# A change to a kernel

A Trainium2 kernel in raw Bass. Each change is traced through the code before it is run; then its result is given, and at the end why.

## The inputs

From the reference program:

~~~python
D_MODEL = 1024
BATCH = 1
SEQ = 256
DEPTH = 1
CONV_WIDTH = 512
CONV_K = 3
N_HEADS = 8
HEAD_DIM = 64
V_DIM = 2 * HEAD_DIM
ATTN_QK = N_HEADS * 2 * HEAD_DIM
ATTN_V = N_HEADS * V_DIM
Q_BLOCK = 128
N_BUCKETS = 32
MAX_DISTANCE = 128
N_EXPERTS = 32
TOP_K = 4
D_EXPERT = D_MODEL
SWIGLU_ALPHA = 1.702
SWIGLU_LIMIT = 7.0
MOE_BLOCK = 256
D_IN = 3 * CONV_WIDTH + 2 * ATTN_QK + ATTN_V + 2 * D_MODEL
EPS = 1e-6
kernel_name = "hybrid_conv_diffattn_moe_adaln_block"
_drawn_inputs = setup_inputs
def setup_inputs(seed: int = 0) -> dict:
    key = jax.random.key(seed)
    ks = jax.random.split(key, 32)
    f32 = jnp.float32
    L = DEPTH
    def nrm(k, shape, scale):
        return jax.random.normal(k, shape, f32) * scale
    return {
        'x': nrm(ks[0], (BATCH, SEQ, D_MODEL), 1.0),
        'c': nrm(ks[1], (BATCH, D_MODEL), 1.0),
        'w_ada': nrm(ks[2], (L, D_MODEL, 6 * D_MODEL), 0.5 * D_MODEL ** -0.5),
        'b_ada': nrm(ks[3], (L, 6 * D_MODEL), 0.02),
        'norm1_g': 1.0 + nrm(ks[4], (L, D_MODEL), 0.02),
        'norm2_g': 1.0 + nrm(ks[5], (L, D_MODEL), 0.02),
        'w_in': nrm(ks[6], (L, D_MODEL, D_IN), D_MODEL ** -0.5),
        'conv_w': nrm(ks[7], (L, CONV_K, CONV_WIDTH), CONV_K ** -0.5),
        'conv_b': nrm(ks[8], (L, CONV_WIDTH), 0.02),
        'w_out_conv': nrm(ks[9], (L, CONV_WIDTH, D_MODEL), CONV_WIDTH ** -0.5),
        'lambda_q1': nrm(ks[10], (L, HEAD_DIM), 0.1),
        'lambda_k1': nrm(ks[11], (L, HEAD_DIM), 0.1),
        'lambda_q2': nrm(ks[12], (L, HEAD_DIM), 0.1),
        'lambda_k2': nrm(ks[13], (L, HEAD_DIM), 0.1),
        'subln_g': 1.0 + nrm(ks[14], (L, V_DIM), 0.02),
        'w_o_attn': nrm(ks[15], (L, ATTN_V, D_MODEL), ATTN_V ** -0.5),
        'w_merge': nrm(ks[16], (L, D_MODEL, D_MODEL), D_MODEL ** -0.5),
        'w_router': nrm(ks[17], (L, D_MODEL, N_EXPERTS), D_MODEL ** -0.5),
        'b_router': nrm(ks[18], (L, N_EXPERTS), 0.01),
        'w_gate_up': nrm(ks[19], (L, N_EXPERTS, D_MODEL, 2 * D_EXPERT), D_MODEL ** -0.5),
        'b_gate_up': nrm(ks[20], (L, N_EXPERTS, 2 * D_EXPERT), 0.02),
        'w_down': nrm(ks[21], (L, N_EXPERTS, D_EXPERT, D_MODEL), D_EXPERT ** -0.5),
        'b_down': nrm(ks[22], (L, N_EXPERTS, D_MODEL), 0.02),
        'rel_bias_table': nrm(ks[23], (N_BUCKETS, N_HEADS), 0.5),
        'normf_g': 1.0 + nrm(ks[24], (D_MODEL,), 0.02),
    }
def setup_inputs(seed=0):
    import zlib
    import numpy as np
    out = dict(_drawn_inputs(seed))
    spreads = {}
    factors = {'norm1_g': 4.313,
     'norm2_g': 27.712,
     'conv_b': 57.152,
     'lambda_q1': 200.0,
     'lambda_q2': 200.0,
     'subln_g': 179.748,
     'b_router': 56.64,
     'b_gate_up': 64.0,
     'b_down': 200.0,
     'normf_g': 24.77,
     'lambda_k2': 6.813,
     'rel_bias_table': 7.046}
    for name, (base, spread) in spreads.items():
        noise = np.random.default_rng([zlib.crc32(name.encode()), seed]).standard_normal(out[name].shape)
        drawn = base * np.exp(spread * noise) if base else spread * noise
        out[name] = __import__('jax').numpy.asarray(drawn.astype(out[name].dtype))
    for name, factor in factors.items():
        out[name] = (out[name] * factor).astype(out[name].dtype)
    return out
~~~

## The kernel

This version passes the check below. Parts that the changes do not touch are left out, as marked.

~~~python
import math
from contextlib import ExitStack
import numpy as np
import concourse.bass as bass
from concourse import mybir
F32 = mybir.dt.float32
F32R = mybir.dt.float32r
I32 = mybir.dt.int32
ALU = mybir.AluOpType
ACT = mybir.ActivationFunctionType
AX = mybir.AxisListType.X
P = 128
D = 1024
S = 256
KD = D // P
# ... lines 16 to 33 left out
SLOT = 2048
# ... lines 35 to 39 left out
LAST_PIECES = [((0, 4), (4, 6), (6, 8)), ((0, 2), (2, 4), (4, 6), (6, 7), (7, 8))]
V_G1, V_CB, V_CW, V_SUB, V_C = 0, 8, 12, 24, 25
NVEC = 33
K_OF = [slice(0, 2), slice(2, 4), slice(4, 8)]
FOURS = [slice(k, 4 * P, 4) for k in range(4)]
M_SH1, M_SC1, M_SH2, M_SC2 = 0, 8, 24, 32
C_ID, C_TRI, C_ONE, C_IOTA, C_THR, C_PAIR, C_FOUR, C_QUAD = 0, 128, 256, 384, 448, 452, 454, 455
NCONST = 455 + 32
NSMALL = 1300
Q0, K0, V0, Q1, K1, V1, CB, CC, CU, GA0, GA1, GB0, GB1, OC0, OC1, WO0, WO1, MG0, MG1 = range(19)
PANEL_COL = {CB: 0, CC: 512, CU: 1024, Q0: 1536, Q1: 2048, K0: 2560, K1: 3072, V0: 3584, V1: 4096,
             GA0: 4608, GA1: 5120, GB0: 5632, GB1: 6144}
CHUNKS = [(p, j) for j in range(2) for p in (Q0, K0, V0)]
# ... lines 53 to 62 stand in the diff
    if _n in ADA_AT:
        STREAM.append(ADA_AT[_n])
STAGE, WIDE, WIDE_UNTIL = 3, 5, 16
BUFFER, BEFORE, USES = {}, {}, {}
_last = {}
_uses = {b: 0 for b in range(WIDE)}
_wide = True
# ... lines 70 to 77 stand in the diff
    BUFFER[_n], USES[_n] = _b, _uses[_b]
BIAS_AFTER = 2
STAGE_ORDER = sorted(range(STAGE), key=lambda b: _last[b])
STAGE_LAST = [STREAM[_last[b]][1] for b in STAGE_ORDER]
AFTER = {7: [("att", 0)], 8: [("att", 1)], 9: [("att", 2)], 10: [("att", 3)], 11: [("att", 4)], 12: [("att", 5)],
         13: [("att", 6)], 14: [("att", 7)], 15: [("att", 8)], 16: [("att", 9)], 17: [("att", 10)],
# ... lines 84 to 90 stand in the diff
        self.eng, self.sem, self.n, self.base = eng, sem, 0, None
    def value(self):
        return self.n if self.base is None else self.base + self.n
    def done(self, ins):
        self.n += 1
        return ins.then_inc(self.sem, 1)
    def wait(self):
        self.eng.wait_ge(self.sem, self.value())
def dap(ap, offset, dims):
    return bass.AP(tensor=ap.tensor, offset=ap.offset + offset, ap=dims)
def backward(ap, blocks):
    dims = [list(ap.ap[0])]
    if blocks > T:
        dims.append([T * P, blocks // T])
    return bass.AP(tensor=ap.tensor, offset=ap.offset + P - 1, ap=dims + [[P, T], [-1, P]])
def block_kernel(nc, x, c, w_ada, b_ada, norm1_g, norm2_g, w_in, conv_w, conv_b, w_out_conv,
# ... lines 107 to 109 left out
    with ExitStack() as ctx:
# ... lines 111 to 119 left out
        def sem(name):
            return ctx.enter_context(nc.semaphore(name))
        x_sb = sb("x_sb", T * D)[:, :].rearrange("p (t n) -> p t n", t=T)
        o_xn = region(2048)
        r_xn = at("r_xn", o_xn, 2048)
# ... lines 125 to 132 left out
        r_gb = at("r_gb", o_gb, 2048)
# ... lines 134 to 138 left out
        in_order = [region(SLOT) for _ in range(STAGE)]
        o_stage = [in_order[STAGE_ORDER.index(b)] for b in range(STAGE)]
# ... lines 141 to 164 left out
        xn = r_xn[:, :].rearrange("p (t n) -> p t n", t=T)
# ... lines 166 to 175 left out
        gb = r_gate[:, 2048:4096].rearrange("p (k n) -> p k n", k=KD)
        bada = r_bada[:, :].rearrange("p (b n) -> p b n", b=4)
        mod_q = [r_work[:, 512 * q:512 * q + 512] for q in range(2)]
        mod = [*mod_q, *(bada[:, b, :] for b in range(1, 4))]
        bT = r_conv[:, 0:1024].rearrange("p (k n) -> p k n", k=KC)
        cT = r_conv[:, 1024:2048].rearrange("p (k n) -> p k n", k=KC)
        bgu = r_cu[:, 1032:1544]
        cu = r_cu[:, 0:1032].rearrange("p (k n) -> p k n", k=KC)
        hot = r_conv[0:NB, 128:512]
        g_sb = r_conv[0:H, 512:896]
        rows = r_conv[0:NVEC, 896:1024]
        cs32 = r_cu[:, 1288:1544].rearrange("p (k n) -> p k n", k=KD)
        lam_rows = r_conv[0:1, 1280:1536].rearrange("p (a n) -> p a n", a=4)
# ... lines 189 to 195 stand in the diff
        attn = r_work[:, 768:1152]
        pT = r_work[:, 1152:1536]
        o_n = r_work[:, 1536:1792].rearrange("p (t n) -> p t n", t=T)
        junk = r_work[:, 1792:2048]
        xg = r_work[:, 0:512].rearrange("p (k n) -> p k n", k=KD)
        g_rows = r_cu[:, 512:1024]
        y2 = r_work[:, 512:1024]
        st = [r_work[:, 1536:1792], r_work[:, 1152:1408]]
        wp = r_work[:, 1792:2048].rearrange("p (t n) -> p t n", t=T)
        g_hot = r_work[:, 2048:2176].rearrange("p (t n) -> p t n", t=T)
        sel = [r_work[:, 2176:2240], r_work[:, 1408:1472]]
        aT = r_work[:, 2240:2752].rearrange("p (c n) -> p c n", c=4)
        aT_last = r_work[:, 0:512].rearrange("p (c n) -> p c n", c=4)
        ident = cst[:, C_ID:C_ID + 128]
        tri = cst[:, C_TRI:C_TRI + 128]
        ones = cst[:, C_ONE:C_ONE + 128]
# ... lines 212 to 247 left out
        ntop = piece(T)
        wsum = piece(T)
        cntm = piece(1)
        over = piece(4)
        last_f = piece(1)
        scrap = piece(3)
        junk2 = r_cu[:, 0:512]
        last_pair = at("last_pair", region(8), 2, I32)
        ps = ctx.enter_context(nc.psum_tensor("ps", [P, 8, 512], F32))
        scratch = nc.dram_tensor("bias_rows", (H, 384), F32, kind="Internal").ap()
        first_landed = [sem(f"first{n}_landed") for n in range(KD)]
        stage_landed = [sem(f"stage{n}_landed") for n in range(WIDE)]
        block_landed = [sem(f"block{n}_landed") for n in range((NSLOT + TWICE) // 2)]
# ... lines 261 to 267 stand in the diff
        ada_h_landed, bada_cleared = sem("ada_h_landed"), sem("bada_cleared")
        bias_in, bias_out, bias_back = sem("bias_in"), sem("bias_out"), sem("bias_back")
        wr_landed, late_landed, nf_landed = sem("wr_landed"), sem("late_landed"), sem("nf_landed")
        vec_turned, vec_ready = sem("vec_turned"), sem("vec_ready")
        c_ready, lam_landed, lam_exp, lam_ready, lam_out = (sem("c_ready"), sem("lam_landed"), sem("lam_exp"),
                                                          sem("lam_ready"), sem("lam_out"))
        csig_ready = sem("csig_ready")
        g_made, g_ready, bias_whole = sem("g_made"), sem("g_ready"), sem("bias_whole")
        sumsq, xn_ready, x_turned = sem("sumsq"), sem("xn_ready"), sem("x_turned")
        xT_act, xT_dve = sem("xT_act"), sem("xT_dve")
        mod_ready, mod_turned, modT_ready = sem("mod_ready"), sem("mod_turned"), sem("modT_ready")
        gate_rows, gates_ready, a1_ready = sem("gate_rows"), sem("gates_ready"), sem("a1_ready")
        half_done, hi_ready, lo_ready = sem("half_done"), sem("hi_ready"), sem("lo_ready")
# ... lines 281 to 311 left out
        def wait_up(eng, j, m, parity, last):
            if last:
                eng.wait_ge(last_landed[TWICE * parity + j], 16)
            elif j % 2 == 0:
                eng.wait_ge(block_landed[slot(j, parity) // 2], 32 * m + 32)
        def wait_down(eng, j, i):
            eng.wait_ge(down_landed[j - TWICE], 16 * i + 16)
        def front_chunk(n):
            halves = BUFFER[n] in (BUFFER[0], BUFFER[1])
            return stage[BUFFER[n]], stage_landed[BUFFER[n]], 16 * USES[n] + 16 * halves
        def wait_chunk(eng, what):
            _, landed, value = front_chunk(STREAM.index(what))
            eng.wait_ge(landed, value)
        def wait_front_used(eng, what):
# ... lines 326 to 332 stand in the diff
            eng.wait_ge(half_done, 2 * LAST_CHUNK[p] + h + 1)
        def panel_bank(p, h):
            return 2 * p + h if p in (Q0, K0, V0) else h
        def wait_evacuated(eng, p, h):
            eng.wait_ge(bank_free[h], p + 1)
        win = w_in[0].rearrange("(k p) n -> p k n", p=P)
        x_dram = x[0].rearrange("(t p) n -> t p n", p=P)
        out_dram = out[0].rearrange("(t p) n -> t p n", p=P)
        def front_source(what, half=0):
            if what[0] == "ada":
                _, b, k = what
                return w_ada[0, P * k:P * k + P, SLOT * b:SLOT * b + SLOT]
            p, j = CHUNKS[what[1]]
            if what[1] < 2:
                first = win[:, 2 * what[1] + half, PANEL_COL[Q0]:PANEL_COL[Q0] + 512]
# ... lines 348 to 356 left out
        def _(sp):
            def load_slot(j, e, parity, last=False):
# ... lines 359 to 361 left out
                elif last:
# ... lines 363 to 365 left out
                if j < UP_SLOTS:
                    d = 4 * P * (j // 2)
                    src = w_gate_up[0, e, d:d + 4 * P, :].rearrange("(p h k) n -> p h (k n)", h=2, k=2)[:, j % 2, :]
                else:
                    d = (j - UP_SLOTS) * 4 * P
                    src = w_down[0, e, d:d + 4 * P, :].rearrange("(p k) n -> p (k n)", k=4)
                sp.dma_start(expert[n][:, :], src).then_inc(landed, 16)
            def load_block(b, e, parity):
                d = 4 * P * b
                src = w_gate_up[0, e, d:d + 4 * P, :].rearrange("(p k) n -> p (k n)", k=4)
                n = slot(2 * b, parity) // 2
                sp.dma_start(blocks[n][:, :], src).then_inc(block_landed[n], 32)
# ... lines 378 to 380 left out
            def ada_quarter(q):
                for c in range(2):
                    n = 2 * q + c
                    for j in range(4):
                        row = P * (4 * c + j)
                        src = w_ada[0, row:row + P, 0:SLOT].rearrange("p (g q n) -> p g q n", g=2, q=4)[:, :, q, :]
                        dst = ada_first[n][:, 512 * j:512 * j + 512].rearrange("p (g n) -> p g n", g=2)
                        sp.dma_start(dst, src).then_inc(first_landed[n], 16)
# ... lines 389 to 396 left out
            def ada_half():
                for c in range(4):
                    n = 4 + c
                    if n >= 5:
                        sp.wait_ge(ada_used, n - 4)
                    for j in range(2):
                        row = P * (2 * c + j)
                        src = w_ada[0, row:row + P, 0:SLOT].rearrange("p (g h n) -> p g h n", g=2, h=2)[:, :, 1, :]
                        dst = ada_first[n][:, 1024 * j:1024 * j + 1024].rearrange("p (g n) -> p g n", g=2)
                        sp.dma_start(dst, src).then_inc(first_landed[n], 16)
# ... lines 407 to 411 left out
            for n, what in enumerate(STREAM):
                if what == ("w", 1):
# ... lines 414 to 416 left out
                if what == ("w", 3):
                    ada_half()
                buf, landed, _ = front_chunk(n)
                if BEFORE[n] is not None:
                    wait_front_used(sp, STREAM[BEFORE[n]])
                if what[0] == "ada":
                    dst = buf[:, :]
                elif what[1] < 2:
                    dst = buf[:, 1024:2048].rearrange("p (q n) -> p q n", q=2)
                    sp.dma_start(buf[:, 0:1024].rearrange("p (q n) -> p q n", q=2),
                                 front_source(what)).then_inc(landed, 16)
                else:
                    dst = buf[:, :].rearrange("p (k n) -> p k n", k=4)
# ... lines 430 to 436 stand in the diff
                    sp.wait_ge(scores_read, H)
                    sp.wait_ge(conv_lo, 1)
                elif early == 1:
                    wait_product(sp, OC1, 1)
                    wait_evacuated(sp, OC1, 1)
                    sp.wait_ge(gates_ready, 2)
                if early is not None:
                    load_slot(early, 0, 0)
            for n in REST:
                if n == 6:
                    wait_product(sp, WO1, 1)
                elif n == 3:
                    sp.wait_ge(m_lo, 4)
                elif n == 4:
                    sp.wait_ge(m_ready, 4)
                    sp.wait_ge(lo_ready, STAGE_LAST[0] + 1)
                elif n == 5:
                    sp.wait_ge(lo_ready, STAGE_LAST[2] + 1)
                elif n == 7:
# ... lines 456 to 495 left out
            def last_down(p):
                for n, (first, end) in enumerate(LAST_PIECES[p]):
# ... lines 498 to 504 left out
                    src = rows_of.rearrange("(p k) n -> p (k n)", k=4)[:, cols]
                    dst = expert[UP_SLOTS + j if p == 0 else j]
                    sp.dma_start(dst[:, cols], src).then_inc(piece_landed[p][n], 16)
# ... lines 508 to 522 left out
        def _(pool):
            own = Steps(pool, pool_step)
            def root(dst, src, n, t=0):
                w = slice(t, t + src.shape[1])
                own.done(nc.gpsimd.tensor_scalar(padded[:, w], src, 1.0 / n, EPS, ALU.mult, ALU.add))
                own.wait()
                return nc.gpsimd.tensor_tensor(dst, padded[:, w], minus_half[:, w], ALU.pow)
            def root_of_halves(t):
                own.done(nc.gpsimd.tensor_tensor(stat[:, 4 + t:5 + t], stat[:, 4 + t:5 + t], stat[:, 6 + t:7 + t],
                                                 ALU.add))
                own.wait()
                return root(stat[:, 2 + t:3 + t], stat[:, 4 + t:5 + t], D, t)
            nc.gpsimd.memset(r_work[:, 0:1024], 0.0).then_inc(bada_cleared, 1)
            nc.gpsimd.memset(r_bada[:, 512:2048], 0.0).then_inc(bada_cleared, 1)
            own.done(nc.gpsimd.memset(minus_half, -0.5))
            pool.wait_ge(sumsq, 2)
            root(stat[:, 2:4], stat[:, 0:2], D).then_inc(r_x_ready, 1)
# ... lines 540 to 546 stand in the diff
                root(ors, oss, VD).then_inc(r_o_ready, 1)
            pool.wait_ge(pT_ready, H)
            pool.wait_ge(o_ready, H)
            nc.gpsimd.memset(y2, 0.0).then_inc(zeroed, 1)
            pool.wait_ge(osq_done, H)
            nc.gpsimd.memset(wp, 0.0).then_inc(zeroed, 1)
            for t in range(T):
                pool.wait_ge(x1_sumsq, T + t + 1)
                root_of_halves(t).then_inc(r_x1_ready, 1)
            for t in range(T):
                pool.wait_ge(fin_sumsq, t + 1)
                root(stat[:, 2 + t:3 + t], stat[:, 4 + t:5 + t], D, t).then_inc(r_fin_made, 1)
        @block.tensor
        def _(pe):
            pe.wait_ge(rows_landed, 16 * 6)
            pe.transpose(ps[:, 7, 0:NVEC], rows, ident[0:NVEC, 0:NVEC]).then_inc(vec_turned, 1)
            def turn_x():
                for t in range(T):
                    pe.wait_ge(xn_ready, t + 1)
                    for k in range(KD):
                        m = pe.transpose(ps[:, 2 + k // 2, (k % 2) * S + t * P:(k % 2) * S + t * P + P],
                                         xn[:, t, k * P:k * P + P], ident)
                m.then_inc(x_turned, 1)
            def bias_rows():
                pe.wait_ge(bias_in, 32)
                pe.wait_ge(modT_ready, 2)
                pe.matmul(ps[0:H, 7, 128:512], table, hot, start=True, stop=True).then_inc(g_made, 1)
# ... lines 574 to 593 stand in the diff
                if c == 0 and q == 0:
                    pe.wait_ge(c_ready, 1)
                elif c == 0:
                    pe.wait_ge(mod_ready, 1)
                pe.wait_ge(first_landed[2 * q + c], 64)
                for r in range(4):
                    m = pe.matmul(ps[32 * r:32 * r + 32, 6, :], cs32[:, 4 * c + r, :],
                                  ada_first[2 * q + c][:, 512 * r:512 * r + 512], start=(c == 0), stop=(c == 1))
                m.then_inc(ada_used, 1)
            def ada_half_chunk(c):
                if c == 0:
                    pe.wait_ge(mod_ready, 2)
                pe.wait_ge(first_landed[4 + c], 32)
                for r in range(4):
                    m = pe.matmul(ps[32 * r:32 * r + 32, 6, :], cs32[:, 2 * c + r // 2, :],
                                  ada_first[4 + c][:, 512 * r:512 * r + 512], start=(c == 0), stop=(c == 3))
                m.then_inc(ada_used, 1)
            def mod_turn(b):
                for j in range(4):
# ... lines 613 to 616 left out
                    elif b == 2:
# ... lines 618 to 631 left out
            pe.wait_ge(mod_ready, 1)
            mod_turn(0)
            keep_warm(1)
            def product_pass(n, step):
# ... lines 636 to 641 left out
                elif step == 1:
# ... lines 643 to 662 left out
            def product(n):
# ... lines 664 to 667 left out
                elif p in (OC0, OC1):
                    hi, lo = b_hi, b_lo
                    pe.wait_ge(conv_lo, 1)
                elif p in (WO0, WO1):
# ... lines 672 to 679 left out
                for h in range(2):
# ... lines 681 to 684 left out
                    elif j == 0 and p > Q0:
# ... lines 686 to 700 left out
                    for group in groups:
                        for i, (out_ap, lhs, rhs) in enumerate(group):
# ... lines 703 to 705 left out
                            if n == 2 and h == 1 and i == 5:
                                pe.wait_ge(mod_ready, 3)
# ... lines 708 to 753 left out
            def mod_step(n):
                if n < 2:
                    pe.wait_ge(mod_ready, n + 4)
# ... lines 757 to 761 left out
                pe.wait_ge(mod_ready, 5)
# ... lines 763 to 766 left out
                for half in range(2):
                    r = 32 * (g + half)
                    mm = pe.matmul(ps[:, 6 + half, :], ones[r:r + 1, :], mod[b][r:r + 1, :], start=True, stop=True)
                mm.then_inc(gate_rows, 1)
            def turn_x1(half, t):
                pe.wait_ge(x1_ready, 2 * half + t + 1)
                for k in range(4):
                    mm = pe.transpose(ps[:, 2 + 2 * t + half, k * P:k * P + P],
                                      x_sb[:, t, 512 * half:512 * half + 512][:, FOURS[k]], ident)
                mm.then_inc(x1_turned, 1)
            def route(half, t):
                if half and t:
                    pe.wait_ge(x1T_dve, 1)
                else:
                    pe.wait_ge(x1T_ready, 2 * half + t + 1)
                for k in range(4 * half, 4 * half + 4):
                    mm = pe.matmul(ps[:, 6 + t, 0:E], x1T[:, k, t * P:t * P + P], wra[:, k, :],
                                   start=(k == 0), stop=(k == KD - 1))
# ... lines 785 to 792 stand in the diff
                    for c in range(3):
                        ada_half_chunk(c)
                if n == 0:
                    product_pass(0, 0)
                    ada_quarter_chunk(1, 0)
                    ada_quarter_chunk(1, 1)
                    product_pass(0, 1)
                    pe.wait_ge(mod_ready, 2)
                    pe.wait_ge(modT_ready, 1)
                    mod_turn(1)
                    product_pass(0, 2)
                elif n in (1, 3):
                    for step in range(3):
# ... lines 806 to 813 stand in the diff
                    else:
                        mod_step(step)
                if n == ROUTER_BIAS:
                    pe.wait_ge(wra_ready, 1)
                    pe.wait_ge(gates_ready, 2)
                    pe.matmul(ps[:, 7, 0:E], ones, wsh, start=True, stop=True).then_inc(bias_r_done, 1)
                if n == LAST_CHUNK[MG1] - 1:
                    for t in range(T):
                        turn_x1(0, t)
            pe.wait_ge(bias_r_ready, 1)
            for t in range(T):
                route(0, t)
            def start_sum(t, half):
# ... lines 827 to 846 left out
            pe.matmul(ps[:, 2, E:2 * E], ones, mask[:, 0, :], start=True, stop=False)
            pe.matmul(ps[:, 2, E:2 * E], tri, mask[:, 1, :], start=False, stop=True).then_inc(pos_done, 1)
            pe.matmul(ps[:, 3, 0:E], ones, mask[:, 0, :], start=True, stop=False)
            pe.matmul(ps[:, 3, 0:E], ones, mask[:, 1, :], start=False, stop=True).then_inc(pos_done, 1)
# ... lines 851 to 880 left out
            def up_product(i, p, m, last):
                pe.wait_ge(xg_ready, 2 * i + 1)
                for k in range(KD):
# ... lines 884 to 891 left out
                    buf = expert[slot(k // 2, p)]
                    for j in range(2):
                        for g in range(2):
                            col = 2048 * (k % 2) + 1024 * g + 512 * j
                            mm = pe.matmul(ps[CAP * g:CAP * g + CAP, j, :], xg[:, 2 * (k % 4) + k // 4, :],
                                           buf[:, col:col + 512], start=False, stop=(k == KD - 1))
                    if k % 2 == 1:
                        mm.then_inc(up_used, 1)
            def down_rows(turned, bank, q, buf):
                g, ch = q // 4, q % 4
                for half in range(2):
                    col = 1024 * ch + 512 * half
                    mm = pe.matmul(ps[CAP * half:CAP * half + CAP, bank, :], turned[:, ch, CAP * g:CAP * g + CAP],
                                   buf[:, col:col + 512], start=(q == 0), stop=(q == F // P - 1))
# ... lines 906 to 962 left out
        def _(act):
# ... lines 964 to 977 left out
            act.wait_ge(x_turned, 1)
# ... lines 979 to 981 left out
            def h_parts():
# ... lines 983 to 985 left out
                for k in (6, 7):
                    ins = act.activation(x_hi[:, k, :], hT[:, k, :], ACT.Identity, scale=a1[:, k:k + 1],
                                         bias=modT[:, M_SH1 + k:M_SH1 + k + 1])
                ins.then_inc(h_hi_ready, 1)
            def split(n):
# ... lines 991 to 993 left out
                src = front_chunk(STREAM.index(("w", n)))[0][:, :].rearrange("p (k n) -> p k n", k=4)
                act.activation(w_hi[n % 2], src, ACT.Copy).then_inc(hi_ready, 1)
            def evacuate(p, h):
                src = ps[:, panel_bank(p, h), :]
                pair = src.rearrange("p (b n) -> p b n", b=2)
# ... lines 999 to 1001 left out
                if p in (Q0, Q1):
                    first = 4 * (p == Q1) + 2 * h
                    ins = act.activation(qT[:, first:first + 2, :].rearrange("p b (t n) -> p b t n", t=T),
                                         backward(src, 2 * T), ACT.Copy, scale=HD ** -0.5)
                elif p in (K0, K1):
                    first = 4 * (p == K1) + 2 * h
                    ins = act.activation(kT[:, first:first + 2, :], pair, ACT.Copy)
                elif p in (V0, V1):
                    first = 512 * (p == V1)
                    ins = act.activation(v_sb[:, h, first:first + 512], src, ACT.Copy)
                elif p == CB:
                    ins = act.activation(bT[:, 2 * h:2 * h + 2, :], pair, ACT.Copy)
                elif p == CC:
                    ins = act.activation(cT[:, 2 * h:2 * h + 2, :], pair, ACT.Copy)
# ... lines 1016 to 1021 stand in the diff
                ins.then_inc(bank_free[h], 1)
            def attention(n):
                if n < H:
                    act.wait_ge(scores_read, n + 1)
                    for s in range(4):
                        b, m = s // 2, s % 2
                        seg = logit[:, m, 0:P] if b == 0 else logit[:, m, P:P + S]
                        ins = act.activation(seg, seg, ACT.Exp, bias=neg_max[:, s:s + 1],
                                             accum_out=sums[:, s:s + 1])
                    ins.then_inc(exp_done, 1)
                if 1 <= n <= H:
                    act.wait_ge(attn_turned, n)
                    if n >= 2:
                        act.wait_ge(pv_done, n - 1)
                    act.activation(pT, ps[:, 4, 0:384], ACT.Copy).then_inc(pT_ready, 1)
                if 2 <= n <= H + 1:
                    act.wait_ge(pv_done, n - 1)
                    for t in range(T):
                        ins = own.done(act.activation(junk[:, 0:P], ps[:, 5, t * P:t * P + P], ACT.Square,
                                                      accum_out=oss[:, t:t + 1]))
                        own.wait()
# ... lines 1043 to 1049 left out
            for n, (p, j) in enumerate(CHUNKS):
# ... lines 1051 to 1071 left out
                if n == BIAS_AFTER:
                    act.wait_ge(bias_out, 16)
                    act.wait_ge(ada_used, 5)
                    act.dma_start(bias_t, dap(scratch, 0, [[1, P], [384, H], [1, S]])).then_inc(bias_back, 16)
                for kind, step in AFTER.get(n, []):
# ... lines 1077 to 1082 left out
                if n == LATE_LOADS:
                    act.wait_ge(ada_added, KD)
# ... lines 1085 to 1096 left out
            act.activation(scrap[:, 0:1], ones[:, 0:1], ACT.Exp)
# ... lines 1098 to 1145 left out
        def _(v):
            own = Steps(v, dve_step)
            def normalise(dst, src, r):
                return v.tensor_scalar(dst, src, r, None, ALU.mult)
# ... lines 1150 to 1153 left out
            own.wait()
            v.tensor_copy(cs32, csig.unsqueeze(2).broadcast_to([P, KD, 32])).then_inc(c_ready, 1)
# ... lines 1156 to 1161 left out
            own.wait()
            v.tensor_reduce(lam_s[:, 0:2], lam[:, :, 0, :], AX, ALU.add).then_inc(lam_exp, 1)
            v.tensor_scalar(sub, vecT[:, V_SUB:V_SUB + 1], 1.0 - LAM_INIT, None, ALU.mult)
            v.wait_ge(x_turned, 1)
            for b in (0, 2):
                v.tensor_copy(hT[:, 2 * b:2 * b + 2, :],
                              ps[:, 2 + b, :].rearrange("p (k n) -> p k n", k=2)).then_inc(xT_dve, 1)
            def bias_and_lam():
                v.wait_ge(lam_exp, 2)
                own.done(v.tensor_tensor(lam_s[:, 4:5], lam_s[:, 3:4], lam_s[:, 2:3], ALU.subtract))
                own.wait()
                v.tensor_scalar(lam_s[:, 4:5], lam_s[:, 4:5], -LAM_INIT, None, ALU.add).then_inc(lam_out, 1)
                v.wait_ge(g_made, 1)
                v.wait_ge(lam_ready, 1)
# ... lines 1176 to 1182 stand in the diff
                v.tensor_tensor(mod[b], ps[:, 6, :], mod[b], ALU.add).then_inc(mod_ready, 1)
            def ada_add(k):
# ... lines 1185 to 1194 stand in the diff
                v.wait_ge(mod_turned, b + 1)
                if b < 2:
                    dst = modT[:, 0:16].rearrange("p (g q j) -> p g q j", g=2, q=4)[:, :, b, :]
                    src = ps[:, 7, 0:4].rearrange("p (g j) -> p g j", g=2)
                elif b == 2:
                    dst = modT[:, 0:16].rearrange("p (g h j) -> p g h j", g=2, h=2)[:, :, 1, :]
                    src = ps[:, 7, 0:8].rearrange("p (j g) -> p g j", g=2)
                else:
                    dst = modT[:, 16 * (b - 2):16 * (b - 1)].rearrange("p (g j) -> p g j", g=4)
                    src = ps[:, 7, :].rearrange("p (j g r) -> p g j r", j=4, r=32)[:, :, :, 0]
                v.tensor_copy(dst, src).then_inc(modT_ready, 1)
            def scale1(b):
                v.wait_ge(modT_ready, b + 1)
                ks = K_OF[b]
                v.scalar_tensor_tensor(out=a1[:, ks], in0=modT[:, M_SC1 + ks.start:M_SC1 + ks.stop], scalar=1.0,
                                       in1=vecT[:, V_G1 + ks.start:V_G1 + ks.stop],
                                       op0=ALU.add, op1=ALU.mult).then_inc(a1_ready, 1)
                v.wait_ge(a1_ready, b + 1)
            def h_parts(b):
# ... lines 1214 to 1216 left out
                for k in range(ks.start, ks.start + 2):
                    ins = v.tensor_scalar(x_hi[:, k, :], hT[:, k, :], a1[:, k:k + 1],
                                          modT[:, M_SH1 + k:M_SH1 + k + 1], ALU.mult, ALU.add)
                ins.then_inc(h_hi_ready, 1)
                for k in range(ks.start, ks.stop):
                    own.done(v.tensor_scalar(h_sb[:, k, :], hT[:, k, :], a1[:, k:k + 1],
                                             modT[:, M_SH1 + k:M_SH1 + k + 1], ALU.mult, ALU.add))
                own.wait()
                v.wait_ge(h_hi_ready, b + 1 if b < 2 else 4)
                v.tensor_tensor(x_lo[:, ks, :], h_sb[:, ks, :], x_hi[:, ks, :], ALU.subtract).then_inc(h_lo_ready, 1)
            def split(n):
                v.wait_ge(hi_ready, n + 1)
                src = front_chunk(STREAM.index(("w", n)))[0][:, :].rearrange("p (k n) -> p k n", k=4)
                v.tensor_tensor(w_lo[n % 2], src, w_hi[n % 2], ALU.subtract).then_inc(lo_ready, 1)
            def attention(n, between):
                if n < H:
# ... lines 1233 to 1237 left out
                    own.done(v.tensor_tensor(logit[:, :, 0:P], ps[:, 2:4, 0:P],
                                             bias_t[:, n, P:S].unsqueeze(1).broadcast_to([P, 2, P]), ALU.add))
                    own.done(v.tensor_tensor(logit[:, :, P:P + S], ps[:, 2:4, P:P + S],
                                             bias_t[:, n, :].unsqueeze(1).broadcast_to([P, 2, S]), ALU.add))
                    own.wait()
# ... lines 1243 to 1253 left out
                if n < H:
                    v.wait_ge(exp_done, n + 1)
                    own.done(v.reciprocal(inv, sums))
                    own.wait()
                    own.done(v.tensor_scalar(inv[:, 1:4:2], inv[:, 1:4:2], nlam, None, ALU.mult))
                    own.wait()
# ... lines 1260 to 1263 left out
                    own.wait()
                    if n >= 1:
                        v.wait_ge(attn_turned, n)
                    for b in range(2):
                        ins = v.scalar_tensor_tensor(out=attn[:, segs[b]], in0=logit[:, 0, segs[b]],
                                                     scalar=inv[:, 2 * b:2 * b + 1], in1=logit[:, 1, segs[b]],
                                                     op0=ALU.mult, op1=ALU.add)
                    ins.then_inc(attn_ready, 1)
                if 2 <= n <= H + 1:
# ... lines 1273 to 1275 left out
                    for t in range(T):
                        ins = normalise(o_n[:, t, :], ps[:, 5, t * P:t * P + P], ors[:, t:t + 1])
                    ins.then_inc(o_ready, 1)
            def mod_step(n):
# ... lines 1280 to 1283 left out
                if n == 2:
                    ins = v.tensor_copy(g1b.rearrange("p (b n) -> p b n", b=2), ps[:, 6:8, :])
                else:
                    for half in range(2):
                        rows_of = slice(CAP * half, CAP * half + CAP)
                        ins = v.tensor_copy(g2h[rows_of, :], ps[rows_of, 6 + half, :])
                ins.then_inc(gates_ready, 1)
            def router_weights():
                v.wait_ge(modT_ready, 5)
                v.wait_ge(wr_landed, 48)
                own.done(v.scalar_tensor_tensor(out=a2, in0=modT[:, M_SC2:M_SC2 + KD], scalar=1.0,
                                                in1=g2n, op0=ALU.add, op1=ALU.mult))
                own.wait()
                own.done(v.tensor_tensor(wra, wr, modT[:, M_SH2:M_SH2 + KD].unsqueeze(2).broadcast_to([P, KD, E]),
                                         ALU.mult))
                own.wait()
                own.done(v.tensor_reduce(wsh, wra.rearrange("p k n -> p n k"), AX, ALU.add))
                own.wait()
# ... lines 1302 to 1310 left out
            def conv_tap(j):
                wait_evacuated(v, CU, 0)
                wait_evacuated(v, CU, 1)
                own.wait()
                for k in range(KC):
                    w = vecT[:, V_CW + j * KC + k:V_CW + j * KC + k + 1]
                    tap = cu[:, k, j:j + S]
                    if j == 0:
                        own.done(v.tensor_scalar(cT[:, k, :], tap, w, vecT[:, V_CB + k:V_CB + k + 1],
                                                 ALU.mult, ALU.add))
                    else:
                        own.done(v.scalar_tensor_tensor(out=cT[:, k, :], in0=tap, scalar=w, in1=cT[:, k, :],
                                                        op0=ALU.mult, op1=ALU.add))
# ... lines 1324 to 1328 left out
            def merge_b(p, h):
# ... lines 1330 to 1334 left out
                v.tensor_tensor(mT[:, 2 * q:2 * q + 2, :], mT[:, 2 * q:2 * q + 2, :], g, ALU.add).then_inc(m_ready, 1)
# ... lines 1336 to 1339 left out
            def residual(half, t):
# ... lines 1341 to 1346 left out
                v.tensor_tensor(x_sb[:, t, cols], x_sb[:, t, cols], tmp, ALU.add).then_inc(x1_ready, 1)
            for b in range(2):
                mod_rows(b)
                mod_cols(b)
                scale1(b)
                h_parts(b)
                split(b)
            for n, (p, j) in enumerate(CHUNKS):
                if n == 1:
                    bias_and_lam()
                    mod_rows(2)
                    mod_cols(2)
                    scale1(2)
                    h_parts(2)
# ... lines 1361 to 1370 stand in the diff
                        conv_u(h)
                    elif p in (OC0, OC1):
                        merge_a(p, h)
                    elif p in (WO0, WO1):
                        merge_b(p, h)
                    elif p == MG0:
                        residual(0, h)
                steps = AFTER.get(n, [])
                if not steps or steps[0][0] != "att":
                    split_next()
                if n in ADA_ADDED:
                    ada_add(ADA_ADDED[n])
                if n == CONV_LO:
# ... lines 1384 to 1393 left out
                if n in CONV_TAPS:
                    conv_tap(CONV_TAPS.index(n))
                if n == CONV_TAPS[-1]:
                    own.wait()
# ... lines 1398 to 1404 left out
                if n == ROUTER_BIAS + 1:
                    v.wait_ge(bias_r_done, 1)
                    v.tensor_tensor(brb, brb, ps[:, 7, 0:E], ALU.add).then_inc(bias_r_ready, 1)
# ... lines 1408 to 1411 left out
            def select(e, parity):
                src = quad[:, bass.ds(e, 1)] if not isinstance(e, int) else quad[:, e:e + 1]
                v.tensor_copy(sel[parity], src.broadcast_to([P, CAP])).then_inc(sel_ready, 1)
            select(0, 0)
            v.tensor_copy(scrap[:, 1:2], ones[:, 0:1]).then_inc(gu_free, 1)
# ... lines 1417 to 1419 left out
            for t in range(T):
                v.wait_ge(logits_done, t + 1)
                v.wait_ge(r_x1_ready, t + 1)
                own.done(v.scalar_tensor_tensor(out=lg[t][:, 0:E], in0=ps[:, 6 + t, 0:E], scalar=stat[:, 2 + t:3 + t],
                                                in1=brb, op0=ALU.mult, op1=ALU.add))
            own.wait()
            for t in range(T):
                own.done(v.max(top[:, t, :], lg[t][:, 0:E]))
            own.wait()
            own.done(v.tensor_copy(rep[:, :, 0:TOPK], top[:, :, 0:TOPK]))
            v.tensor_scalar(ntop, top[:, :, 0], -1.0, None, ALU.mult).then_inc(lg_ready, 1)
            own.wait()
            for t in range(T):
                own.done(v.match_replace(left[:, t, :], rep[:, t, :], lg[t], -TAKEN))
            own.wait()
# ... lines 1435 to 1439 left out
            own.wait()
            own.done(v.tensor_reduce(wsum, ex, AX, ALU.add))
            own.wait()
            own.done(v.reciprocal(wsum, wsum))
            own.wait()
# ... lines 1445 to 1447 left out
            own.done(v.scalar_tensor_tensor(out=posm, in0=ps[:, 2, 0:2 * E].rearrange("p (t n) -> p t n", t=T),
                                            scalar=1.0, in1=mask, op0=ALU.add, op1=ALU.mult))
            own.wait()
            def gather_hot(e):
                for t in range(T):
                    ins = v.tensor_scalar(g_hot[:, t, :], iota, posm[:, t, bass.ds(e, 1)] if not isinstance(e, int)
                                          else posm[:, t, e:e + 1], stat[:, 2 + t:3 + t], ALU.is_equal, ALU.mult)
                ins.then_inc(hot_ready, 1)
            def tokens_in():
# ... lines 1457 to 1459 left out
                src = ps[:, 2, :].rearrange("p (q h n) -> p q h n", q=4, h=2)
                for qs in (slice(0, 2), slice(2, 4)):
                    own.done(v.tensor_tensor(dst[:, qs], src[:, qs], per_chunk(a2, qs), ALU.mult))
                    own.wait()
                    v.tensor_tensor(dst[:, qs], dst[:, qs], per_chunk(modT[:, M_SH2:M_SH2 + KD], qs),
                                    ALU.add).then_inc(xg_ready, 1)
# ... lines 1466 to 1471 left out
            own.wait()
            own.done(v.tensor_scalar(over[:, 0:ROUNDS - 1], thr, cntm, None, ALU.is_lt))
            own.wait()
            own.done(v.tensor_reduce(last_f, over[:, 0:ROUNDS - 1], AX, ALU.add))
            own.wait()
            own.done(v.tensor_scalar(last_f, last_f, float(E // 2), float(E // 2 - 1), ALU.mult, ALU.add))
            own.wait()
            own.done(v.tensor_scalar(over[:, 0:1], last_f, -1.0, None, ALU.add))
            own.wait()
            own.done(v.tensor_copy(last_pair[0:1, 0:1], last_f[0:1, :]))
            own.done(v.tensor_copy(last_pair[0:1, 1:2], over[0:1, 0:1]))
            own.wait()
            v.tensor_copy(scrap[:, 2:3], ones[:, 0:1]).then_inc(routed, 1)
# ... lines 1485 to 1488 left out
            own.wait()
            final = v.value_load(last_pair[0:1, 0:1], min_val=E // 2 - 1, max_val=ROUNDS * E // 2 - 1)
            def ready(m, p, last):
# ... lines 1492 to 1498 left out
                for t in range(T):
                    ins = v.tensor_scalar(wp[:, t, :].rearrange("p (h n) -> p h n", h=2),
                                          iota.unsqueeze(1).broadcast_to([P, 2, CAP]), posm[:, t, bass.ds(e, 1)],
                                          comb[:, t, bass.ds(e, 1)], ALU.is_equal, ALU.mult)
                ins.then_inc(wp_ready, 1)
                v.wait_ge(wp_ready, i + 2)
                own.done(v.tensor_scalar(posm[:, :, bass.ds(e, 1)], posm[:, :, bass.ds(e, 1)], float(-CAP), None,
                                         ALU.add))
            ready(0, 0, False)
            before, per_pair = own.n, 2 * 4
            def pair(m, last):
                for p in range(2):
# ... lines 1511 to 1521 left out
                    own.done(v.scalar_tensor_tensor(out=lin, in0=lin, scalar=1.0, in1=glu, op0=ALU.add, op1=ALU.mult))
                    own.wait()
# ... lines 1524 to 1565 left out
def constants():
    cst = np.zeros((P, NCONST), np.float32)
    cst[:, C_ID:C_ID + P] = np.eye(P)
    cst[:, C_TRI:C_TRI + P] = np.triu(np.ones((P, P)), 1)
# ... lines 1570 to 1596 left out
~~~

## The check

Each version is built for the chip and then run in the instruction-level simulator with its race detector on. The run must end, and the outputs must be finite and agree with the reference within bounds. A version can fail by a data race, a semaphore race, a deadlock, NaN or inf, wrong values, a read of memory that it has not written, or a refusal by the build. The simulator fills memory that was never written with NaN and refuses most reads of bytes that still belong to an earlier tile.

## Change 1, to the kernel above

~~~diff
--- before.py
+++ after.py
@@ -53,10 +53,11 @@
 CHUNKS += [(p, j) for p in range(Q1, 19) for j in range(1 if p in (OC0, OC1) else 2)]
 CHUNK_NO = {pj: n for n, pj in enumerate(CHUNKS)}
 LAST_CHUNK = {p: CHUNK_NO[(p, 0 if p in (OC0, OC1) else 1)] for p in range(19)}
-ADA_AT = {7 + k: ("ada", 1, k) for k in range(KD)}
+ADA_AT = {9 + k: ("ada", 1, k) for k in range(KD)}
 ADA_AT.update({3 + k if k < 4 else 10 + 2 * k: ("ada", 2, k) for k in range(KD)})
 ADA_ADDED = {2 + k if k < 4 else 8 + 2 * k: k for k in range(KD)}
-ADA_SUMMED = 23
+ADA_SUMMED = {1: 18, 2: 23}
+FEW_FROM = 7
 STREAM = []
 for _n in range(len(CHUNKS)):
     STREAM.append(("w", _n))
@@ -70,8 +71,12 @@
 for _n in range(len(STREAM)):
     _wide = _wide and not (STREAM[_n][0] == "w" and STREAM[_n][1] > WIDE_UNTIL)
     _b = min(range(WIDE if _wide else STAGE), key=lambda b: _last.get(b, -1))
-    if STREAM[_n][0] == "ada" and not _wide:
+    if STREAM[_n][0] == "ada" and STREAM[_n][1] == 1:
+        _b = STAGE + STREAM[_n][2] % 2
+    elif STREAM[_n][0] == "ada" and not _wide:
         _b = WIDE - 1
+    elif STREAM[_n][0] == "w" and STREAM[_n][1] >= FEW_FROM:
+        _b = min(range(STAGE), key=lambda b: _last.get(b, -1))
     BEFORE[_n] = _last.get(_b)
     _last[_b] = _n
     _uses[_b] += 1
@@ -84,7 +89,7 @@
          20: [("modt", 0)], 25: [("modt", 1)], 26: [("modt", 2)], 27: [("modt", 3)]}
 LATE_LOADS = 24
 CONV_TAPS, CONV_HI, CONV_LO, ROUTER_WEIGHTS, ROUTER_BIAS, BDOWN_SCALED = (17, 19, 21), 23, 24, 26, 28, 29
-EARLY = {11: 2, 28: 0, 33: 1}
+EARLY = {20: 2, 28: 0, 33: 1}
 REST = [6, 3, 4, 5, 7, 8, 9]
 class Steps:
     def __init__(self, eng, sem):
@@ -189,7 +194,7 @@
         table = r_conv[0:NB, 1536:1544]
         lam_s = r_conv[0:1, 1544:1552]
         csig = r_conv[:, 1552:1560]
-        ada_acc = r_gb[:, :]
+        ada_acc = {1: r_xn[:, :], 2: r_gb[:, :]}
         nfb = r_gb[:, 0:D]
         g1b, g2h = r_gb[:, 0:D], r_gb[:, D:D + 512]
         logit = r_work[:, 0:768].rearrange("p (m n) -> p m n", m=2)
@@ -261,7 +266,7 @@
         down_landed = [sem(f"down{n}_landed") for n in range(NSLOT - TWICE)]
         last_landed = [sem(f"last{n}_landed") for n in range(2 * TWICE)]
         piece_landed = [[sem(f"last_down{p}_piece{n}_landed") for n in range(len(LAST_PIECES[p]))] for p in range(2)]
-        ada_added = sem("ada_added")
+        ada_added, ada_pool_added = sem("ada_added"), sem("ada_pool_added")
         ada_used, up_used, down_used = sem("ada_used"), sem("up_used"), sem("down_used")
         x_landed, rows_landed, ada_b_landed = sem("x_landed"), sem("rows_landed"), sem("ada_b_landed")
         ada_rest_landed = sem("ada_rest_landed")
@@ -326,7 +331,7 @@
             if what[0] == "ada" and what[1] == 2:
                 eng.wait_ge(ada_added, what[2] + 1)
             elif what[0] == "ada":
-                eng.wait_ge(ada_used, KD * what[1] + what[2] + 1)
+                eng.wait_ge(ada_pool_added, what[2] + 1)
             else:
                 eng.wait_ge(lo_ready, what[1] + 1)
         def wait_product(eng, p, h):
@@ -430,7 +435,7 @@
                 sp.dma_start(dst, front_source(what, 1)).then_inc(landed, 16)
                 early = EARLY.get(what[1]) if what[0] == "w" else None
                 if early == 2:
-                    sp.wait_ge(x_turned, 1)
+                    sp.wait_ge(ada_used, KD + 1)
                     sp.wait_ge(h_hi_ready, 4)
                     sp.wait_ge(h_lo_ready, 3)
                 elif early == 0:
@@ -540,7 +545,21 @@
             pool.wait_ge(bias_back, 16)
             nc.gpsimd.affine_select(out=bias_t, in_=bias_t, compare_op=ALU.is_ge, fill=MASKED, base=2 * P - 1,
                                     pattern=[[0, H], [-1, S]], channel_multiplier=-1).then_inc(bias_whole, 1)
+            def ada_add(k):
+                wait_chunk(pool, ("ada", 1, k))
+                src = front_chunk(STREAM.index(("ada", 1, k)))[0][:, :]
+                if k == 0:
+                    pool.wait_ge(x_turned, 1)
+                    ins = nc.gpsimd.tensor_scalar(ada_acc[1], src, cs32[:, k, 0:1], None, ALU.mult)
+                else:
+                    own.done(nc.gpsimd.tensor_scalar(src, src, cs32[:, k, 0:1], None, ALU.mult))
+                    own.wait()
+                    pool.wait_ge(ada_pool_added, k)
+                    ins = nc.gpsimd.tensor_tensor(ada_acc[1], ada_acc[1], src, ALU.add)
+                ins.then_inc(ada_pool_added, 1)
+            pool.wait_ge(c_ready, 1)
             for h in range(H):
+                ada_add(h)
                 pool.wait_ge(osq_done, h + 1)
                 if h >= 1:
                     pool.wait_ge(o_ready, h)
@@ -574,20 +593,11 @@
             def lam_column():
                 pe.wait_ge(lam_out, 1)
                 pe.matmul(ps[:, 7, 16:17], ones[0:1, :], lam_s[:, 4:5], start=True, stop=True).then_inc(lam_ready, 1)
-            def ada_chunk(b, k):
-                if k == 0:
-                    pe.wait_ge(mod_ready, b + 2)
-                wait_chunk(pe, ("ada", b, k))
-                buf = front_chunk(STREAM.index(("ada", b, k)))[0]
+            def ada_sum(b):
+                pe.wait_ge(mod_ready, b + 2)
+                pe.wait_ge(ada_pool_added if b == 1 else ada_added, KD)
                 for g in range(4):
-                    m = pe.matmul(ps[32 * g:32 * g + 32, 6, :], cs32[:, k, :], buf[:, 512 * g:512 * g + 512],
-                                  start=(k == 0), stop=(k == KD - 1))
-                m.then_inc(ada_used, 1)
-            def ada_sum():
-                pe.wait_ge(mod_ready, 4)
-                pe.wait_ge(ada_added, KD)
-                for g in range(4):
-                    m = pe.matmul(ps[32 * g:32 * g + 32, 6, :], ones[:, 0:32], ada_acc[:, 512 * g:512 * g + 512],
+                    m = pe.matmul(ps[32 * g:32 * g + 32, 6, :], ones[:, 0:32], ada_acc[b][:, 512 * g:512 * g + 512],
                                   start=True, stop=True)
                 m.then_inc(ada_used, 1)
             def ada_quarter_chunk(q, c):
@@ -785,8 +795,6 @@
                 if half:
                     mm.then_inc(logits_done, 1)
             for n in range(len(CHUNKS)):
-                if n in ADA_AT and ADA_AT[n][1] == 1:
-                    ada_chunk(*ADA_AT[n][1:])
                 if n == 2:
                     bias_rows()
                     lam_column()
@@ -806,8 +814,9 @@
                         product_pass(n, step)
                 else:
                     product(n)
-                if n == ADA_SUMMED:
-                    ada_sum()
+                for b in (1, 2):
+                    if n == ADA_SUMMED[b]:
+                        ada_sum(b)
                 for kind, step in AFTER.get(n, []):
                     if kind == "att":
                         attention(step)
@@ -1016,6 +1025,8 @@
                 else:
                     gate = ga if p in (GA0, GA1) else gb
                     first = 4 * (p in (GA1, GB1)) + 2 * h
+                    if p == GA0:
+                        act.wait_ge(ada_pool_added, KD)
                     if p == GB0:
                         act.wait_ge(ada_added, KD)
                     ins = act.activation(gate[:, first:first + 2, :], pair, ACT.Sigmoid)
@@ -1176,7 +1187,7 @@
                 v.tensor_copy(g_sb, ps[0:H, 7, 128:512]).then_inc(g_ready, 1)
                 v.tensor_copy(nlam, ps[:, 7, 16:17]).then_inc(lam_ready, 1)
             def mod_rows(b):
-                v.wait_ge(ada_used, (2, 4, KD, 2 * KD, 2 * KD + 1)[b])
+                v.wait_ge(ada_used, (2, 4, KD, KD + 1, KD + 2)[b])
                 v.wait_ge(ada_b_landed if b < 2 else ada_h_landed, 32)
                 if b >= 3:
                     v.wait_ge(ada_rest_landed, 64)
@@ -1185,10 +1196,10 @@
                 wait_chunk(v, ("ada", 2, k))
                 src = front_chunk(STREAM.index(("ada", 2, k)))[0][:, :]
                 if k == 0:
-                    ins = v.tensor_scalar(ada_acc, src, cs32[:, k, 0:1], None, ALU.mult)
+                    ins = v.tensor_scalar(ada_acc[2], src, cs32[:, k, 0:1], None, ALU.mult)
                 else:
                     v.wait_ge(ada_added, k)
-                    ins = v.scalar_tensor_tensor(out=ada_acc, in0=src, scalar=cs32[:, k, 0:1], in1=ada_acc,
+                    ins = v.scalar_tensor_tensor(out=ada_acc[2], in0=src, scalar=cs32[:, k, 0:1], in1=ada_acc[2],
                                                  op0=ALU.mult, op1=ALU.add)
                 ins.then_inc(ada_added, 1)
             def mod_cols(b):
@@ -1361,10 +1372,9 @@
                 def split_next():
                     if n + 2 < len(CHUNKS):
                         split(n + 2)
-                if ADA_AT.get(n) == ("ada", 1, KD - 1):
-                    mod_rows(3)
-                if n == ADA_SUMMED + 1:
-                    mod_rows(4)
+                for b in (1, 2):
+                    if n == ADA_SUMMED[b] + 1:
+                        mod_rows(b + 2)
                 ends = n == LAST_CHUNK[p]
                 for h in range(2 if ends else 0):
                     if p == CU:
~~~

### Trace

1. The diff, hunk by hunk.
 - `ADA_AT` moves block 1 from chunks 7..14 to 9..16. `ADA_SUMMED` becomes {1: 18, 2: 23}, and `FEW_FROM = 7` is new.
 - Buffer choice: block 1 alternates buffers 3 and 4, and "w" chunks from 7 on use buffers 0..2.
 - `EARLY` slot 2 moves from chunk 11 to chunk 20.
 - `ada_acc` gains `r_xn[:, :]` (2048 columns); semaphore `ada_pool_added` is new.
 - SP's reuse wait for block 1 becomes `ada_pool_added`; the early==2 wait becomes `ada_used >= KD + 1`.
 - Pool gains `ada_add(k)`, PE loses `ada_chunk`, and `ada_sum(b)` serves both blocks.
 - ACT waits for `ada_pool_added` at GA0. DVE thresholds become 2, 4, 8, 9, 10, and `mod_rows(3)` moves to n==19.

2. Stream collisions. `ADA_AT.update` writes block 2 at 3,4,5,6 (k<4) and at 10+2k = 18,20,22,24 (k=4..7). Block 1 occupies 9..16, so no key is overwritten and all eight stay. Every block 1 entry precedes chunk 17 in the stream: ("ada",1,7) follows ("w",16). `_wide` becomes False only at ("w",17), as before.

3. Buffers by hand. STREAM is w0,w1,w2,w3,a2.0,w4,a2.1,w5,a2.2,w6,a2.3,w7,w8,w9,a1.0,w10,a1.1 and so on. Positions 0..4 take buffers 0..4: w3 has 3 and a2.0 has 4. Position 5 w4→0, a2.1→1, w5→2, a2.2→3, w6→4, a2.3→0. Then w7 (position 11) takes the lowest of buffers 0..2, with lasts 10,6,7, giving 1; w8→2; w9→0; a1.0→3 (`BEFORE` = position 8, a2.2); w10→1; a1.1→4 (`BEFORE` = position 9, w6); w11→2; a1.2→3 (`BEFORE` = a1.0); later ones alternate. After wide ends, block 2's k=4..7 use buffer 4. The first, a2.4, has a1.7 before it and waits `ada_pool_added >= 8`; the others wait on `ada_added`.

4. Which SBUF do buffers 3 and 4 occupy? Their definition is in left-out lines. The early==2 wait formerly named `x_turned`, `h_hi_ready` and `h_lo_ready`, which points to slot 2 covering xn and h memory. `x_turned` meant the end of reads of `r_xn`; now `ada_used >= KD + 1` = 9 replaces it. `r_xn` is read last by `ada_sum(1)`, which makes the ninth increment: quarter chunks 4, half chunks 4, then the sum. The early==2 load sits after ("w",20), and chunk 18's PE work does not depend on it. Slot 2 is thus not loaded over the accumulator. Buffers 3 and 4 held data up to WIDE_UNTIL before and still do, and buffer 4 holds block 2's k=4..7 after it.

5. Does `ada_used >= 9` also imply x was turned? PE runs `turn_x` long before. `ada_add(0)` on Pool waits `x_turned` before its first write to `r_xn`, so PE's reads of `xn` are complete. Who else reads `r_xn`? DVE writes xn rows before the turn, and PE needed `xn_ready`. This closes on `pool.wait_ge(x_turned, 1)`.

6. Pool trips. k=0: waits for the chunk, then `tensor_scalar(ada_acc[1], src, cs32[:, 0, 0:1], ...)`. All operands are SBUF fp32, legal on GpSimd. `c_ready` orders cs32. k=1: `own.done(tensor_scalar(src, src, ...))`, `own.wait()`, `ada_pool_added >= 1`, then add. k=7 waits 7 and leaves 8. The in-place product is overwritten by SP only after `ada_pool_added >= k+1`, and increments on k are ordered. Buffer 3's a1.2 waits 1, a1.3 waits 2. Correct.

7. Does cs32 survive? It lives in `r_cu[:, 1288:1544]`, overlapping `bgu = r_cu[:, 1032:1544]`. Previously PE's last read of cs32 was `ada_chunk(1,7)` at n=14 and DVE's was block 2 k=7. DVE's last is `ada_add(7)`, with `ADA_ADDED` 8+14 = 22. LATE_LOADS at 24 waits `act.wait_ge(ada_added, KD)`, which covers DVE reads. Pool's reads are also ordered directly: ACT waits `ada_pool_added >= KD` at p == GA0, and GA0's chunks come after OC1/CU panels. Panels 3..8 (Q1..CU) fill chunks 6..17, GA0 is 18,19, GA1 20,21, GB0 22,23. GA0's evacuation at chunk 19 precedes LATE_LOADS on the same ACT stream, so a wait stands in front of the load. Closed.

8. Why the GA0 wait? `gate` for GA0 writes `ga`, probably in the buffer 3 or 4 memory, as GB0's wait protects `gb` in `r_gate[:, 2048:4096]` for block 2. Buffer 4 holds a2.4..7 until `ada_added` 8; buffer 3 ends with a1.6. With GA0 written to `r_gate[:, 0:2048]`, buffer 3, the wait covers a1.6. The `WIDE_UNTIL` chunks no longer lie there: w7 and up use 0..2. w3 and w6 were split far earlier. Buffer 4 at GB0 is covered by `ada_added >= KD`. This is consistent.

9. Deadlock between Pool and the front. Pool's loop is `for h: ada_add(h)`, then `osq_done >= h+1` and `o_ready >= h`. `osq_done` h+1 follows attention n = h+2, at AFTER chunk 9+h. ada_add(h) needs a1.h, which SP issues after ("w",9+h). SP for a1.h waits `ada_pool_added >= h-1`, i.e. ada_add(h-2), which comes after `osq_done >= h-2` and `o_ready >= h-3`. Take h=7: ada_add(5) follows osq_done(5), attention step 6 at chunk 13. SP is blocked at stream entry a1.7, so w16 is loaded but w17 is not. Chunk 13 needs no w17: DVE splits n+2 = 15, already loaded. For h=2: a1.2 after w11 needs ada_add(0), which has no osq wait but needs a1.0 and the preceding Pool waits on `bias_back`, at BIAS_AFTER=2. No cycle.

10. Late side: root for head 7 needs ada_add(7), hence a1.7 after w16. `r_o_ready` for head 7 serves attention step 9 at chunk 16. DVE at chunk 16 waits for a1.7, which waits ada_add(5), from step 13. DVE at attention(9) sits before or after split(18)? SP loads w17 and w18 into buffers 0..2, waiting for `lo_ready` of w14 and w15, already split. No cycle. OC0's waits remain behind.

11. PE's `ada_sum(1)` at n=18, step ends: `mod_ready >= 3` is from `mod_rows(2)` and `ada_pool_added >= 8`. Bank 6 was read by mod_rows(2) and then `modt` step 0 stands at AFTER[20], on bank 7. `mod_step(0)` waits `mod_ready >= 4`, from `mod_rows(3)` at DVE n=19, whose `ada_used >= 9` is met by the sum at PE n=18. `ada_sum(2)` at 23 waits `mod_ready >= 4`; mod_rows(4) at DVE 24 waits 10. `modt` step 1 at 25 follows. Does attention use bank 6 in 9..18? The old sums held bank 6 open through 7..14, so the new use at 18 is narrower, and `mod_ready >= 3` still protects it.

12. PE's removed `wait_chunk` calls: `ada_sum` reads only the accumulator, and `ones` was already read. All four groups have start and stop. The operand is fp32 as in the block 2 form. `r_xn` lies in a region of 2048 columns, matching 4×512.

13. `STAGE_ORDER` uses `_last` for the stages, and the new assignment can change it. `STAGE_LAST` indexes `STREAM[...][1]` as a chunk number, requiring "w" entries: late stages hold w35..w37, because ada uses 3 and 4. `REST` waits name `STAGE_LAST[0]` and `[2]` by order, and `in_order` regions follow the same order.

14. `front_chunk` adds 16 for buffers shared with w0 and w1, `USES` counts from the actual assignment, and a1.k in buffers 3 and 4 gets the right value, e.g. a1.0 is buffer 3's third use, value 48. The DMA for w4 in buffer 0 gives 16·2+16 = 48, matched.

15. EARLY moved to chunk 20: SP waits `ada_used >= 9` there. That needs PE n=18, which needs w18, loaded, and DVE's split(18), available. The block on SP after w20 does not hold w18. No cycle with early 28 and 33. The h waits are long met.

16. Forecast: no fault stands out. The riskiest new access is Pool's accumulation over `r_xn` with the later expert load. It is closed by `pool.wait_ge(x_turned, 1)` before and `sp.wait_ge(ada_used, KD + 1)` after. The remaining doubt is the memory of buffers 3 and 4, whose lines are left out. The version is expected to pass.

Verdict before the run: it passes the check (chance of passing: 80 in 100).

### Result

The version passed the check. It also gave the right result on a Trainium2 chip.

## Why change 1 passed

A near version deadlocked:

~~~text
DeadlockException: Deadlock detected!
simulate(): machine quiescent with 12 timeline(s) still parked — deadlock:
  Core 0: ACT waits for SP, SP waits for PL, PL waits for ACT.
  The program has branches, so an instruction said to be still to come may never run.
  Core 0: ACT is stuck at I-3388 (EventSemaphore, just before kernel.py:1004): stage2_landed (Sem110) is 48 and must be >= 64. SP I-170 (DMACopy, kernel.py:435) would add 16, but comes 1 instruction after I-168, where SP is stuck; 8 more instructions would add to it.
[cut]
~~~

From that version to this one:

~~~diff
--- before.py
+++ after.py
@@ -54,5 +54,5 @@
 CHUNK_NO = {pj: n for n, pj in enumerate(CHUNKS)}
 LAST_CHUNK = {p: CHUNK_NO[(p, 0 if p in (OC0, OC1) else 1)] for p in range(19)}
-ADA_AT = {8 + k: ("ada", 1, k) for k in range(KD)}
+ADA_AT = {9 + k: ("ada", 1, k) for k in range(KD)}
 ADA_AT.update({3 + k if k < 4 else 10 + 2 * k: ("ada", 2, k) for k in range(KD)})
 ADA_ADDED = {2 + k if k < 4 else 8 + 2 * k: k for k in range(KD)}
@@ -560,9 +560,9 @@
             pool.wait_ge(c_ready, 1)
             for h in range(H):
+                ada_add(h)
                 pool.wait_ge(osq_done, h + 1)
                 if h >= 1:
                     pool.wait_ge(o_ready, h)
                 root(ors, oss, VD).then_inc(r_o_ready, 1)
-                ada_add(h)
             pool.wait_ge(pT_ready, H)
             pool.wait_ge(o_ready, H)
~~~

The easiest place to break is the ring of SP, Pool and ACT during attention. From k=2 on, SP waits `ada_pool_added` before reusing buffer 3 or 4 for block 1. Pool interleaves those additions with `pool.wait_ge(osq_done, h + 1)`, which ACT supplies from attention.

In the near version block 1's k=2 load stands before ("w",11). It needs `ada_add(0)`, which sat behind `osq_done >= 1`. That comes from attention step 2, at chunk 9. ("w",11) is buffer 2's fourth use, so its value is 64, exactly the `stage2_landed` value ACT lacks (48 held). By the hunk offsets, line 1004 is the `act.activation(w_hi[n % 2], ...)` of ACT's `split`, so ACT stands at the split of chunk 11. The call is in left-out lines; the deadlock fits a split two ahead, at chunk 9, in front of attention step 2. SP waits for Pool, Pool for ACT, ACT for SP.

Here `ada_add(h)` comes first in the loop and `ADA_AT` starts at 9. The load for k stands before ("w",10+k). It needs `ada_add(k-2)`, hence `osq_done >= k-2` from chunk 6+k, while a split two ahead wants that chunk at 8+k: two chunks of slack, against none before. Either edit alone was not run. The rule comes from the code and the message: waits must not close a ring.

The trace in hindsight. The forecast was right. Step 9 decided it: it traced `ada_add(h-2)` against `osq_done >= h-2` and the chunk that attention reaches, and found no ring. It recounts correctly. Step 10 covers the last head.
Step 13 is false in "late stages hold w35..w37": there are 36 chunks, so the last is 35 and the three stages end with w33, w34 and w35. They are still "w" entries.
Step 7 is false in "GA0's chunks come after OC1/CU panels": they come after CU (16, 17), but OC1 is chunk 27, after GA0. Its order of GA0 before LATE_LOADS stands. Step 10's "from step 13" should read chunk 13, where attention step 6 runs.
Steps 4, 8 and 13 rest on left-out lines for the memory of buffers 3 and 4, the slots and the `REST` regions; step 9 took ACT's place of splitting from DVE's `split(n + 2)`. The pass shows no race or deadlock there in the checker, and the chip run gave the right result.

To carry over. When reuse of a load buffer is made to wait on an engine that also waits on later pipeline work, count for a middle trip which chunk load stands behind that wait and which chunk's work releases it. The release must come before any engine whose work leads to that release needs that load.
